# A change to a kernel

A Trainium2 kernel in raw Bass for eight cores. Each change is traced through the code before it is run; then its result is given, and at the end why.

## The inputs

From the reference program:

~~~python
D_MODEL = 1024
BATCH = 1
SEQ = 512
DEPTH = 1
GRID_W = 64
CTX_LEN = 256
N_HEADS = 8
QK_NOPE_DIM = 128
ROPE_DIM = 64
V_HEAD_DIM = 128
QK_HEAD_DIM = QK_NOPE_DIM + ROPE_DIM
Q_LORA_RANK = 256
KV_LORA_RANK = 128
ROPE_BASE = 10000.0
ATTN_SCALE = QK_HEAD_DIM ** -0.5
Q_BLOCK = 128
POOL_WINDOWS = (2, 4, 8, 16)
POOL_GROUPS = 4
POOL_WIDTH = D_MODEL
POOL_GROUP_DIM = POOL_WIDTH // POOL_GROUPS
N_BRANCHES = 2
KV_IN = KV_LORA_RANK + ROPE_DIM
Q_OFF = KV_IN
POOL_OFF = Q_OFF + Q_LORA_RANK
GATE_OFF = POOL_OFF + POOL_WIDTH
IN_WIDTH = GATE_OFF + N_BRANCHES * D_MODEL
PEER_HEADS = 8
N_KEYS = 128
N_EXPERTS = N_KEYS * N_KEYS
PEER_QDIM = 256
PEER_HALF = PEER_QDIM // 2
PEER_TOPK = 16
TOKEN_CHUNK = 128
EPS = 1e-6
kernel_name = "hybrid_mla_pool_peer_dit_block"
_drawn_inputs = setup_inputs
def setup_inputs(seed: int = 0) -> dict:
    key = jax.random.key(seed)
    ks = jax.random.split(key, 22)
    f32 = jnp.float32
    def nrm(k, shape, scale):
        return jax.random.normal(k, shape, f32) * scale
    def gain(k, shape):
        return 1.0 + 0.1 * jax.random.normal(k, shape, f32)
    return {
        "x": nrm(ks[0], (BATCH, SEQ, D_MODEL), 1.0),
        "c": nrm(ks[1], (BATCH, D_MODEL), 1.0),
        "ctx": nrm(ks[2], (BATCH, CTX_LEN, D_MODEL), 1.0),
        "c_ctx": nrm(ks[3], (D_MODEL,), 1.0),
        "w_ada": nrm(ks[4], (DEPTH, D_MODEL, 6 * D_MODEL), 0.5 * D_MODEL ** -0.5),
        "b_ada": nrm(ks[5], (DEPTH, 6 * D_MODEL), 0.01),
        "g_mix_pre": gain(ks[6], (DEPTH, D_MODEL)),
        "g_mix_post": gain(ks[7], (DEPTH, D_MODEL)),
        "g_ffn_pre": gain(ks[8], (DEPTH, D_MODEL)),
        "g_ffn_post": gain(ks[9], (DEPTH, D_MODEL)),
        "w_in": nrm(ks[10], (DEPTH, D_MODEL, IN_WIDTH), D_MODEL ** -0.5),
        "g_q_lora": gain(ks[11], (DEPTH, Q_LORA_RANK)),
        "w_uq": nrm(ks[12], (DEPTH, Q_LORA_RANK, N_HEADS * QK_HEAD_DIM), Q_LORA_RANK ** -0.5),
        "g_kv_lora": gain(ks[13], (DEPTH, KV_LORA_RANK)),
        "w_ukv": nrm(ks[14], (DEPTH, KV_LORA_RANK, N_HEADS * (QK_NOPE_DIM + V_HEAD_DIM)), KV_LORA_RANK ** -0.5),
        "w_pool": nrm(ks[15], (DEPTH, POOL_GROUPS, POOL_GROUP_DIM, POOL_GROUP_DIM), POOL_GROUP_DIM ** -0.5),
        "pool_scale": gain(ks[16], (DEPTH, POOL_WIDTH)),
        "w_out": nrm(ks[17], (DEPTH, D_MODEL, D_MODEL), D_MODEL ** -0.5),
        "peer_wq": nrm(ks[18], (DEPTH, D_MODEL, PEER_HEADS * PEER_QDIM), D_MODEL ** -0.5),
        "peer_keys": nrm(ks[19], (DEPTH, 2, N_KEYS, PEER_HALF), PEER_HALF ** -0.5),
        "peer_u": nrm(ks[20], (DEPTH, N_EXPERTS, D_MODEL), D_MODEL ** -0.5),
        "peer_v": nrm(ks[21], (DEPTH, N_EXPERTS, D_MODEL), D_MODEL ** -0.5),
    }
def setup_inputs(seed=0):
    import zlib
    import numpy as np
    out = dict(_drawn_inputs(seed))
    spreads = {}
    factors = {'g_q_lora': 3.154}
    for name, (base, spread) in spreads.items():
        noise = np.random.default_rng([zlib.crc32(name.encode()), seed]).standard_normal(out[name].shape)
        drawn = base * np.exp(spread * noise) if base else spread * noise
        out[name] = __import__('jax').numpy.asarray(drawn.astype(out[name].dtype))
    for name, factor in factors.items():
        out[name] = (out[name] * factor).astype(out[name].dtype)
    return out
~~~

## The kernel

This version passes the check below. Parts that the changes do not touch are left out, as marked.

~~~python
import concourse.bass as bass
from concourse import mybir
from contextlib import ExitStack
F32 = mybir.dt.float32
U32 = mybir.dt.uint32
ALU = mybir.AluOpType
ACT = mybir.ActivationFunctionType
AX = mybir.AxisListType
CORES = 8
P = 128
D = 1024
KC = D // P
T = 512
C = 256
KEYS = T + C
KT = KEYS // P
LT = T // P
OWN = T // CORES
PAD = 8
SPAN = OWN + 2 * PAD
MINE = slice(PAD, PAD + OWN)
H = 8
LAT = 128
ROPE = 64
KV_W = LAT + ROPE
QDIM = 192
SCALE = float(QDIM) ** -0.5
WINDOWS = (2, 4, 8, 16)
PH = 8
HG = PH // 2
NK = 128
TOPK = 16
SLOTS = HG * TOPK
EPS = 1e-6
CHUNK = 2 * D
QUARTER = P // 4
LOWEST = -3.0e38
COLS = {"b_ada": 48, "g_mix_pre": KC, "g_mix_post": KC, "g_ffn_pre": KC, "g_ffn_post": KC,
        "g_q": 2, "g_kv": 1, "eps": 1, "quarter": 2}
COL_AT = {}
# ... lines 41 to 44 left out
NCOLS = _n
TABLES = {"rot_cos": LT * ROPE // 2, "rot_sin": LT * ROPE, "rot_q": 3 * ROPE // 2}
TAB_AT = {}
# ... lines 48 to 51 left out
NTAB = _n
SAME = {"iota": TOPK, "inv_count": len(WINDOWS) * OWN, "inside": SPAN}
SAME_AT = {}
# ... lines 55 to 58 left out
NSAME = _n
NROWS = P + D // 2 + NSAME
_ORDER = ("ada_mix*8 w_lora w_gate*2 uq*2 ada_rows uk w_gate*2 ada_rows w_gate*2 ada_rows w_gate*2 ada_rows "
          "ada_rows w_poolx*2 ada_rows w_poolx*2 ada_rows uv w_pool ada_rows w_out*2 ada_rows w_out*2 ada_rows*3 wq*8 "
          "ada_rows*4")
def _stream():
    seen, stream = {}, []
    for item in _ORDER.split():
        name, _, n = item.partition("*")
        for _ in range(int(n or 1)):
            stream.append((name, seen.get(name, 0), "dve" if name == "ada_rows" else "pe"))
            seen[name] = seen.get(name, 0) + 1
    return stream
STREAM = _stream()
AT = {(n, i): at for at, (n, i, _) in enumerate(STREAM)}
ROUTE_BEFORE = [0, 4, 16, 32]
AT_ONCE = SLOTS - 6
def _use_count(at):
    return sum(1 for _, _, e in STREAM[:at + 1] if e == STREAM[at][2])
class Steps:
    def __init__(self, eng, sem):
        self.eng, self.sem, self.n = eng, sem, 0
    def add(self, ins):
        ins.then_inc(self.sem, 1)
        self.n = self.n + 1
    def sync(self):
        self.eng.wait_ge(self.sem, self.n)
    def link(self, ins):
        self.add(ins)
        self.sync()
def build(nc, a, out):
    ctx = ExitStack()
    with ctx:
        arena_bytes = nc.sbuf_bytes_remaining // 64 * 64
        ctx.enter_context(nc.sbuf_tensor("arena", [P, arena_bytes // 4], F32))
        base = nc.sbuf_base - arena_bytes
        class Region:
            def __init__(self, at):
                self.at = at
            def __call__(self, name, shape, dt=F32):
                n = 4
                for s in shape[1:]:
                    n *= s
                n = (n + 31) // 32 * 32
                assert self.at + n <= arena_bytes, (name, self.at + n, arena_bytes)
                t = nc.alloc_sbuf_tensor_at(name, list(shape), dt, offset=base + self.at)
                self.at += n
                return t
        sb = Region(0)
        ident = sb("ident", [P, P])
        ones = sb("ones", [P, P])
# ... lines 110 to 149 left out
        EARLY = sb.at
        x_t = sb("x_t", [P, KC, KEYS])
        LATE_END = sb.at
        START = sb.at
        w_kv = sb("w_kv", [P, KC, KV_W])
        w_kva = sb("w_kva", [P, KC, 2, KV_W])
        START_END = sb.at
# ... lines 157 to 159 left out
        x_std = sb("x_std", [P, KEYS])
        mod_row_start = sb.at
        mod_row = [sb(f"mod_row{b}", [P, 2 * P]) for b in range(2)]
        x_rs = sb("x_rs", [P, KT])
# ... lines 164 to 166 left out
        kv_start = sb.at
        kv_sb = sb("kv_sb", [P, KT, KV_W])
        rot_a = sb("rot_a", [P, LT, ROPE])
        rot_b = sb("rot_b", [P, LT, ROPE])
        krd = sb("krd", [P, KT, 2, ROPE])
        kv_end = sb.at
        ckvn = sb("ckvn", [P, KT, LAT])
        ckv_t = sb("ckv_t", [P, KEYS])
        kr_t = sb("kr_t", [P, KEYS])
        cq_tok = sb("cq_tok", [P, P])
        cq_sq = sb("cq_sq", [P, 2, OWN])
        cqn = sb("cqn", [P, 2, OWN])
        qr_swap = sb("qr_swap", [P, H // 2, ROPE])
        qr = sb("qr", [P, 2, P])
        p_t_start = sb.at
        p_t = sb("p_t", [P, KT, H * OWN])
        mrg_tok = sb("mrg_tok", [P, D // 2])
        RING_AT = sb.at
        sb = Region(p_t_start)
        sq_x = [sb(f"sq_x{b}", [P, KEYS]) for b in range(2)]
        same_rows = sb("same_rows", [P, NROWS])
        assert sb.at <= RING_AT
        sb = Region(silu_bc_start)
        qn = sb("qn", [P, H * OWN])
        q_lat = sb("q_lat", [P, H * OWN])
        assert sb.at <= x_std_start
        qn_tok = sb("qn_tok", [P, H // 2 * P])
        qr_tok = sb("qr_tok", [P, H // 2, ROPE])
        assert sb.at <= mod_row_start
        o_lat = Region(mod_row_start)("o_lat", [P, H * OWN])
        sb = Region(START)
        prob = [sb(f"prob{b}", [P, KEYS]) for b in range(4)]
        gates = sb("gates", [P, 2, D // 2])
        mrg = sb("mrg", [P, KC, OWN])
        assert sb.at <= START_END
        sb = Region(kv_start)
# ... lines 203 to 207 left out
        sb = Region(EARLY)
# ... lines 209 to 212 left out
        sb = Region(EARLY)
# ... lines 214 to 235 left out
        sb = Region(RING_AT)
        RING = (arena_bytes - RING_AT) // (4 * CHUNK)
        ring = [sb(f"ring{b}", [P, CHUNK]) for b in range(RING)]
        ps = ctx.enter_context(nc.psum_tensor("ps", [P, 8, 512], F32))
        def bank(n, w=512):
            return ps[:, n, 0:w]
        def banks2(n, w):
            return ps[:, n:n + 2, :].rearrange("p a b -> p (a b)")[:, 0:w]
        def tiles(n, w=OWN):
            return ps[:, n, 0:KC * w].rearrange("p (k t) -> p k t", t=w)
        def col(name, n=0):
            return cols[:, COL_AT[name] + n:COL_AT[name] + n + 1]
        def colv(name):
            return cols[:, COL_AT[name]:COL_AT[name] + COLS[name]]
        def table(name):
            return tab[:, TAB_AT[name]:TAB_AT[name] + TABLES[name]]
        def alike(name):
            return same[:, SAME_AT[name]:SAME_AT[name] + SAME[name]]
        def chunk(name, i, parts):
            w = a[name].shape[2]
            return ring[AT[name, i] % RING][:, 0:w].rearrange("p (a b) -> p a b", a=parts)
        def sem(name):
            return ctx.enter_context(nc.semaphore(name))
        rows_loaded, rows_spread, rows_copied = map(sem, ("rows_loaded", "rows_spread", "rows_copied"))
        silu_cleared, ident_ready, fold_ready = map(sem, ("silu_cleared", "ident_ready", "fold_ready"))
        cond_in, cols_in, table_in, keys_in, kv_w_in = map(
            sem, ("cond_in", "cols_in", "table_in", "keys_in", "kv_w_in"))
        x_in = [sem(f"x_in{i}") for i in range(4)]
        ring_in = [sem(f"ring_in{b}") for b in range(RING)]
        rows_in = [sem(f"rows_in{b}") for b in range(RING)]
        pe_used, dve_used, v_used = sem("pe_used"), sem("dve_used"), sem("v_used")
        dve_step, act_step, pool_step = sem("dve_step"), sem("act_step"), sem("pool_step")
        ones_ready, silu_ready, silu_row_done = map(
            sem, ("ones_ready", "silu_ready", "silu_row_done"))
        silu_spread, silu_row_ready = sem("silu_spread"), sem("silu_row_ready")
        sq_ready, sq_used, x_std_ready, xn_ready = map(sem, ("sq_ready", "sq_used", "x_std_ready", "xn_ready"))
        x_std_turned, w_kva_ready = sem("x_std_turned"), sem("w_kva_ready")
        shift_kv_done, shift_kv_ready = sem("shift_kv_done"), sem("shift_kv_ready")
        x_sum_done, x_part_ready = sem("x_sum_done"), sem("x_part_ready")
        mod_rows_ready, mod_done = sem("mod_rows_ready"), sem("mod_done")
        mod_copied, a_mix_ready, h_ready = map(sem, ("mod_copied", "a_mix_ready", "h_ready"))
        kv_done, kv_copied, kv_std_ready, ckvn_ready, kr_ready = map(
            sem, ("kv_done", "kv_copied", "kv_std_ready", "ckvn_ready", "kr_ready"))
        ckv_turned, kr_turned, ckv_t_ready, kr_t_ready = map(
            sem, ("ckv_turned", "kr_turned", "ckv_t_ready", "kr_t_ready"))
        cq_tok_ready, cq_turned = sem("cq_tok_ready"), sem("cq_turned")
        cq_sq_ready, cq_sum_done, cq_std_ready, cqn_ready = map(
            sem, ("cq_sq_ready", "cq_sum_done", "cq_std_ready", "cqn_ready"))
        qn_tok_ready, qr_tok_ready, q_heads_turned = map(sem, ("qn_tok_ready", "qr_tok_ready", "q_heads_turned"))
        qn_ready, qr_ready, q_lat_ready = sem("qn_ready"), sem("qr_ready"), sem("q_lat_ready")
        s_done, max_ready, exp_ready, prob_ready = map(sem, ("s_done", "max_ready", "exp_ready", "prob_ready"))
        pt_turned, pt_even, pt_odd = sem("pt_turned"), sem("pt_even"), sem("pt_odd")
        o_lat_done, o_lat_ready = sem("o_lat_done"), sem("o_lat_ready")
        h_pool_ready, pool_tok_ready, pool_turned, pooled_ready = map(
            sem, ("h_pool_ready", "pool_tok_ready", "pool_turned", "pooled_ready"))
        gates_ready, gp_ready, mrg_tok_ready, mrg_turned, mrg_ready = map(
            sem, ("gates_ready", "gp_ready", "mrg_tok_ready", "mrg_turned", "mrg_ready"))
        y_tok_ready, y_turned = sem("y_tok_ready"), sem("y_turned")
# ... lines 294 to 307 left out
        NCH = len(STREAM)
        def wait_free(eng, at):
            before = at - RING
            if before < 0:
                return
            if before >= NCH:
                eng.wait_ge(v_used, before - NCH + 1)
            else:
                eng.wait_ge(pe_used if STREAM[before][2] == "pe" else dve_used, _use_count(before))
        def wait_chunk(eng, name, i):
            at = AT[name, i]
            eng.wait_ge(ring_in[at % RING], 16 * (at // RING + 1))
        def wait_used(eng, name, i):
            eng.wait_ge(pe_used, _use_count(AT[name, i]))
        block = ctx.enter_context(nc.Block())
        @block.sync
        def _(sp):
            for at, (name, i, _) in enumerate(STREAM):
                if at < 4:
                    sp.dma_start(x_t[:, 2 * at:2 * at + 2, :].rearrange("p k t -> p (k t)"), a["x_t"][at]).then_inc(x_in[at], 16)
                if at == 1:
                    sp.dma_start(w_kv[:, :, :], a["w_kv"]).then_inc(kv_w_in, 16)
                wait_free(sp, at)
                w = a[name].shape[2]
                sp.dma_start(ring[at % RING][:, 0:w], a[name][i]).then_inc(ring_in[at % RING], 16)
            for n in range(2):
                w = slice(n * D // 4, (n + 1) * D // 4)
                sp.wait_ge(out_ready, n + 1)
                sp.dma_start(out[:, w], x_mid_tok[:, w]).then_inc(out_stored, 16)
            sp.wait_ge(out_stored, 32)
        @block.gpsimd
        def _(pool):
            step = Steps(pool, pool_step)
            g = nc.gpsimd
            g.memset(ones[:, :], 1.0).then_inc(ones_ready, 1)
            pool.wait_ge(ones_ready, 1)
            g.affine_select(ident[:, :], ones[:, :], pattern=[[-1, P]], compare_op=ALU.is_equal, fill=0.0, base=0,
                            channel_multiplier=1).then_inc(ident_ready, 1)
            g.memset(silu[:, :, :], 0.0).then_inc(silu_cleared, 1)
            for i in range(4):
                pool.wait_ge(x_in[i], 16)
            step.link(g.tensor_copy(x_own[:, :, :], x_t[:, :, MINE]))
            pool.wait_ge(rows_copied, 1)
            pool.wait_ge(h_ready, KC)
            pool.wait_ge(kv_done, 1)
            inside = alike("inside").unsqueeze(1).to_broadcast([P, KC, SPAN])
            inv = alike("inv_count").rearrange("p (g t) -> p g t", t=OWN)
            step.link(g.tensor_tensor(h_in[:, :, :], h_own[:, :, :], inside, ALU.mult))
            step.link(g.tensor_tensor(win[0][:, :, 1:SPAN], h_in[:, :, 0:SPAN - 1], h_in[:, :, 1:SPAN], ALU.add))
            lo, hi, sh, cur = 1, SPAN, 1, 0
            for n in range(len(WINDOWS)):
                step.link(g.tensor_tensor(h_pool[:, n, :, :], win[cur][:, :, MINE],
                                          inv[:, n, :].unsqueeze(1).to_broadcast([P, KC, OWN]), ALU.mult))
                g.tensor_tensor(h_pool[:, n, :, :], h_pool[:, n, :, :], h_in[:, :, MINE],
                                ALU.subtract).then_inc(h_pool_ready, 1)
                if n < len(WINDOWS) - 1:
                    nl, nh = lo + sh, hi - sh
                    step.link(g.tensor_tensor(win[1 - cur][:, :, nl:nh], win[cur][:, :, nl - sh:nh - sh],
                                              win[cur][:, :, nl + sh:nh + sh], ALU.add))
                    lo, hi, sh, cur = nl, nh, 2 * sh, 1 - cur
            pool.wait_ge(gates_ready, 2)
            pool.wait_ge(rows_copied, 2)
            g.tensor_tensor(gates[:, 1, :], gates[:, 1, :], scale_row[:, :], ALU.mult).then_inc(gp_ready, 1)
            for s in range(SLOTS):
                at = NCH + s
                if s == SLOTS // 2:
                    pool.wait_ge(gcol_ready, 1)
                    g.tensor_tensor(gcol_diag[:, :, :], ident[:, :].unsqueeze(1).to_broadcast([P, KC, P]),
                                    gcol_ffn[:, :].unsqueeze(2).to_broadcast([P, KC, P]), ALU.mult).then_inc(gdiag_ready, 1)
                if s % 8 == 0:
                    pool.wait_ge(idx_ready, s // 8 + 1)
                wait_free(pool, at)
                if s == SLOTS - 1:
                    break
                g.indirect_dma_start(out=ring[at % RING][:, :], out_offset=None, in_=a["experts"],
                                     in_offset=bass.IndirectOffsetOnAxis(ap=idx[:, s:s + 1], axis=0),
                                     ).then_inc(rows_in[s % RING], 16)
            halves = a["experts"].rearrange("e (t d) -> (e t) d", t=2)
            pool.wait_ge(idx_last_ready, 2)
            for n, rows_of in enumerate((rows_in[s % RING], v_last_in)):
                g.indirect_dma_start(out=ring[at % RING][:, n * D:(n + 1) * D], out_offset=None, in_=halves,
                                     in_offset=bass.IndirectOffsetOnAxis(ap=idx_last[n][:, :], axis=0),
                                     ).then_inc(rows_of, 16)
        @block.scalar
        def _(act):
# ... lines 393 to 397 left out
            act.wait_ge(ones_ready, 1)
            f(spare[:, 0:1], ones[:, 0:1], ACT.Silu)
            act.wait_ge(cond_in, 16)
            act.wait_ge(silu_cleared, 1)
            f(silu[:, :, 0:2], cond[:, :, :], ACT.Silu).then_inc(silu_ready, 1)
            f(spare[:, 1:2], ones[:, 0:1], ACT.Sqrt)
            def square(k):
                act.wait_ge(x_in[k // 2], 16)
                if k >= 2:
                    act.wait_ge(sq_used, k - 1)
                f(sq_x[k % 2][:, :], x_t[:, k, :], ACT.Square).then_inc(sq_ready, 1)
            def mod_copy(k):
                wait_used(act, "ada_mix", k)
                if k >= 2:
                    act.wait_ge(mod_done, k - 1)
                f(mod_row[k % 2][:, :], bank(5 + k % 2, 2 * P), ACT.Copy).then_inc(mod_rows_ready, 1)
            def modulate(k):
                act.wait_ge(xn_ready, 1)
                act.wait_ge(a_mix_ready, k + 1)
                f(h_own[:, k, :], h_own[:, k, :], ACT.Identity, scale=a_mix[:, k, 0:1],
                  bias=modc[:, k, 0, 0:1]).then_inc(h_ready, 1)
            act.wait_ge(rows_spread, 1)
            f(same[:, :], bank(7, NSAME), ACT.Copy).then_inc(rows_copied, 1)
            f(scale_row[:, :], bank(4), ACT.Copy).then_inc(rows_copied, 1)
            square(0)
            square(1)
            act.wait_ge(cols_in, 16)
            for k in range(KC):
                mod_copy(k)
                if k < 3:
                    square(2 * k + 2)
                    square(2 * k + 3)
                if k == 2:
                    act.dma_start(tab[:, :], a["tab"]).then_inc(table_in, 16)
                    act.dma_start(keys[:, :, :], a["keys"]).then_inc(keys_in, 16)
                if k == 3:
                    act.wait_ge(sq_used, KC)
                    f(x_std[:, :], banks2(0, KEYS), ACT.Copy).then_inc(x_part_ready, 1)
                if k == 4:
                    act.wait_ge(x_sum_done, 1)
                    f(x_std[:, :], banks2(0, KEYS), ACT.Sqrt, scale=1.0 / (QUARTER * D),
                      bias=col("eps")).then_inc(x_std_ready, 1)
                if k >= 5:
                    modulate(2 * k - 10)
                    modulate(2 * k - 9)
            modulate(KC - 2)
            modulate(KC - 1)
            act.wait_ge(shift_kv_done, 1)
            for at in (0, QUARTER):
                f(shift_kv[at:at + 1, 0:LAT], ps[at:at + 1, 2, 2 * KV_W:2 * KV_W + LAT], ACT.Copy).then_inc(shift_kv_ready, 1)
                f(shift_kv[at:at + 1, LAT:], ps[at:at + 1, 3, 2 * KV_W:2 * KV_W + ROPE], ACT.Copy).then_inc(shift_kv_ready, 1)
            wait_used(act, "w_lora", 0)
            f(cq_tok[:, :], bank(0, P), ACT.Copy).then_inc(cq_tok_ready, 1)
            act.wait_ge(cq_turned, 1)
            f(cq_sq[:, :, :], bank(1, 2 * OWN).rearrange("p (a t) -> p a t", t=OWN), ACT.Square).then_inc(cq_sq_ready, 1)
            for t in range(KT):
                act.wait_ge(kv_copied, t // 2 + 1)
                step.add(f(prob[0][:, t * LAT:(t + 1) * LAT], kv_sb[:, t, 0:LAT], ACT.Square, accum_out=kv_ss[:, t:t + 1]))
            act.wait_ge(cq_sum_done, 1)
            f(tok_std[:, :], bank(7, OWN), ACT.Sqrt, scale=0.5 / P, bias=col("eps")).then_inc(cq_std_ready, 1)
            step.sync()
            f(kv_std[:, :], kv_ss[:, :], ACT.Sqrt, scale=1.0 / LAT, bias=col("eps")).then_inc(kv_std_ready, 1)
            act.wait_ge(ckv_turned, 1)
            f(ckv_t[:, :], banks2(2, KEYS), ACT.Copy).then_inc(ckv_t_ready, 1)
            wait_used(act, "uq", 1)
            f(qn_tok[:, :], bank(0), ACT.Copy).then_inc(qn_tok_ready, 1)
            act.wait_ge(q_heads_turned, 1)
            f(qn[:, :], bank(2), ACT.Copy).then_inc(qn_ready, 1)
            def prob_exp(qt):
                act.wait_ge(max_ready, qt + 1)
                f(prob[qt][:, :], banks2(2 * (qt % 2), KEYS), ACT.Exp, bias=nmax[:, qt:qt + 1],
                  accum_out=rsum[:, qt:qt + 1]).then_inc(exp_ready, 1)
            def pt_copy(qt):
                act.wait_ge(pt_turned, qt + 1)
                f(p_t[:, :, qt * P:(qt + 1) * P], banks2(4, KEYS).rearrange("p (k q) -> p k q", q=P),
                  ACT.Copy).then_inc(pt_even, 1)
            prob_exp(0)
            prob_exp(1)
# ... lines 476 to 482 left out
            wait_used(act, "w_poolx", 3)
            f(pool_tok[:, :], bank(6), ACT.Copy).then_inc(pool_tok_ready, 1)
            act.wait_ge(pool_turned, 1)
            f(pooled[:, :, :], tiles(7), ACT.Copy).then_inc(pooled_ready, 1)
            act.wait_ge(mrg_turned, 1)
            f(mrg[:, :, :], tiles(3), ACT.Copy).then_inc(mrg_ready, 1)
            wait_used(act, "w_out", 3)
            f(y_tok[:, :], bank(4), ACT.Copy).then_inc(y_tok_ready, 1)
            act.wait_ge(y_turned, 1)
            f(y_sq[:, :, :], tiles(5), ACT.Square).then_inc(y_sq_ready, 1)
            act.wait_ge(y_sum_done, 1)
            f(tok_std[:, :], bank(6, OWN), ACT.Sqrt, scale=1.0 / D, bias=col("eps")).then_inc(y_std_ready, 1)
            act.wait_ge(x_mid_ready, 1)
            f(y_sq[:, :, :], x_mid[:, :, :], ACT.Square).then_inc(xm_sq_ready, 1)
            act.wait_ge(xm_sum_done, 1)
            f(tok_std[:, :], bank(7, OWN), ACT.Sqrt, scale=1.0 / D, bias=col("eps")).then_inc(xm_std_ready, 1)
            def route_copies(hg):
                wait_used(act, "wq", 2 * hg + 1)
                f(q_tok[hg % 2][:, :, :], bank(2 + hg % 2, 2 * P).rearrange("p (a t) -> p a t", t=P),
                  ACT.Copy).then_inc(q_tok_ready, 1)
                act.wait_ge(q_turned, hg + 1)
                f(q_t[hg % 2][:, :, :], bank(4 + hg % 2, 2 * P).rearrange("p (a t) -> p a t", t=P),
                  ACT.Copy).then_inc(q_t_ready, 1)
                act.wait_ge(sc_done, hg + 1)
                f(s_sb[hg][:, :, :], bank(6 + hg % 2, 2 * NK).rearrange("p (a n) -> p a n", n=NK),
                  ACT.Copy).then_inc(sc_copied, 1)
            def gate_e(hg):
                act.wait_ge(logits_ready, hg + 1)
                f(gate[:, hg, :], gate[:, hg, :], ACT.Exp, accum_out=gsum[:, hg:hg + 1]).then_inc(gate_exp, 1)
            route_copies(0)
            act.wait_ge(hf_turned, 1)
            f(hf_tok[:, :], banks2(0, D), ACT.Copy).then_inc(hf_tok_ready, 1)
            route_copies(1)
            route_copies(2)
            route_copies(3)
            for s in range(SLOTS):
# ... lines 519 to 522 left out
                if s == SLOTS - 8:
                    act.wait_ge(final_rows_done, 1)
                    f(x_mid_tok[:, :], bank(4), ACT.Copy).then_inc(final_rows_ready, 1)
                    f(gcol_row[:, :], bank(5), ACT.Copy).then_inc(final_rows_ready, 1)
            f(spare[:, 2:3], col("eps"), ACT.Sqrt)
            act.wait_ge(v_used, SLOTS)
            f(y_sq.rearrange("p k t -> p (k t)"), bank(2), ACT.Square, accum_out=o_ss[:, :]).then_inc(o_sq_ready, 1)
            act.wait_ge(o_sum_done, 1)
            f(o_std[:, :], bank(3, 1), ACT.Sqrt, scale=1.0 / D, bias=col("eps")).then_inc(o_std_ready, 1)
        @block.vector
        def _(dve):
# ... lines 534 to 536 left out
            def per_token(t):
                return t.unsqueeze(1).to_broadcast([P, KC, OWN])
            def per_feature(t):
                return t.unsqueeze(2).to_broadcast([P, KC, OWN])
            dve.wait_ge(silu_ready, 1)
            v.tensor_copy(silu_bc[:, :, :], silu[:, :, 0:1].to_broadcast([P, KC, P])).then_inc(silu_spread, 1)
            dve.wait_ge(ident_ready, 1)
            for n in range(2):
                v.tensor_tensor(fold[:, n * OWN:(n + 1) * OWN], ident[:, 0:OWN], ident[:, OWN:2 * OWN],
                                ALU.add).then_inc(fold_ready, 1)
            dve.wait_ge(silu_row_done, 1)
            v.tensor_copy(silu_row[:, :], banks2(2, D)).then_inc(silu_row_ready, 1)
            dve.wait_ge(cols_in, 16)
            for k in range(KC):
                dve.wait_ge(mod_done, k + 1)
                both = bada[:, 0:2 * KC].rearrange("p (w k) -> p w k", w=2)[:, :, k:k + 1].to_broadcast([P, 2, 2])
                v.tensor_tensor(modc[:, k, :, :], ps[:, 7, 0:4].rearrange("p (w s) -> p w s", w=2),
                                both, ALU.add).then_inc(mod_copied, 1)
                dve.wait_ge(mod_copied, k + 1)
                v.tensor_scalar(a_mix[:, k, :], modc[:, k, 1, :], 1.0, col("g_mix_pre", k),
                                ALU.add, ALU.mult).then_inc(a_mix_ready, 1)
                dve.wait_ge(a_mix_ready, k + 1)
                dve.wait_ge(kv_w_in, 16)
                for s in range(2):
                    v.tensor_scalar(w_kva[:, k, s, :], w_kv[:, k, :], a_mix[:, k, s:s + 1], None,
                                    ALU.mult).then_inc(w_kva_ready, 1)
                if k == 4:
                    dve.wait_ge(x_std_ready, 1)
                    step.link(v.reciprocal(own_rs[:, :], x_std[:, 0:SPAN]))
                    dve.wait_ge(x_std_turned, 1)
                    step.add(v.reciprocal(x_rs[:, :], ps[:, 1, C:C + KT]))
                    v.tensor_tensor(h_own[:, :, :], x_t[:, :, 0:SPAN], own_rs[:, :].unsqueeze(1).to_broadcast([P, KC, SPAN]),
                                    ALU.mult).then_inc(xn_ready, 1)
            step.link(v.tensor_scalar(gq_scaled[:, :], colv("g_q"), SCALE, None, ALU.mult))
            def mod_rows(i):
                if i == 0:
                    dve.wait_ge(silu_row_ready, 1)
                wait_chunk(dve, "ada_rows", i)
                rows = chunk("ada_rows", i, 2)
                for n in range(2):
                    m = 2 * i + n
                    ins = v.scalar_tensor_tensor(out=rows[:, n, :], in0=rows[:, n, :], scalar=1.0, in1=silu_row[:, :],
                                                 op0=ALU.mult, op1=ALU.mult, accum_out=modf_raw[:, m:m + 1])
                    if n == 0:
                        step.add(ins)
                    else:
                        ins.then_inc(dve_used, 1)
            def mod_vector(n):
                dve.wait_ge(dve_used, 4 * n + 4)
                step.sync()
                at = slice(n * KC, (n + 1) * KC)
                step.link(v.tensor_tensor(modf[:, at], modf_raw[:, at], bada[:, (2 + n) * KC:(3 + n) * KC], ALU.add))
                return modf[:, at]
            dve.wait_ge(kv_done, 1)
            for n in range(KT // 2):
                v.tensor_tensor(kv_sb[:, 2 * n:2 * n + 2, :], bank(2 + n, 2 * KV_W).rearrange("p (a w) -> p a w", w=KV_W),
                                x_rs[:, 2 * n:2 * n + 2].unsqueeze(2).to_broadcast([P, 2, KV_W]),
                                ALU.mult).then_inc(kv_copied, 1)
            dve.wait_ge(kv_copied, KT // 2)
            dve.wait_ge(table_in, 16)
            cos = table("rot_cos").rearrange("p (t a f) -> p t a f", a=2, f=ROPE // 4)
            sin = table("rot_sin").rearrange("p (t r) -> p t r", r=ROPE)
            def pairs(t):
                return t.rearrange("p t (a h f) -> p t a h f", a=2, h=2)
# ... lines 601 to 607 left out
            dve.wait_ge(kv_std_ready, 1)
            step.link(v.reciprocal(kv_rs[:, :], kv_std[:, :]))
            v.tensor_tensor(ckvn[:, :, :], kv_sb[:, :, 0:LAT], kv_rs[:, :].unsqueeze(2).to_broadcast([P, KT, LAT]),
                            ALU.mult).then_inc(ckvn_ready, 1)
# ... lines 612 to 619 left out
            dve.wait_ge(kr_turned, 1)
            v.tensor_copy(kr_t[:, :], banks2(4, KEYS)).then_inc(kr_t_ready, 1)
            mod_rows(0)
            wait_used(dve, "uq", 1)
# ... lines 624 to 636 left out
            wait_used(dve, "uk", 0)
            v.tensor_scalar(q_lat[:, :], bank(0), col("g_kv"), None, ALU.mult).then_inc(q_lat_ready, 1)
            def row_max(qt):
                dve.wait_ge(s_done, qt // 2 + 1)
                v.tensor_reduce(nmax[:, qt:qt + 1], banks2(2 * (qt % 2), KEYS), AX.X, ALU.max,
                                negate=True).then_inc(max_ready, 1)
            def norm_rows(qt):
                dve.wait_ge(exp_ready, qt + 1)
                step.link(v.reciprocal(rinv[:, qt:qt + 1], rsum[:, qt:qt + 1]))
                v.tensor_scalar(prob[qt][:, :], prob[qt][:, :], rinv[:, qt:qt + 1], None, ALU.mult).then_inc(prob_ready, 1)
            def pt_copy(qt):
                dve.wait_ge(pt_turned, qt + 1)
                v.tensor_copy(p_t[:, :, qt * P:(qt + 1) * P],
                              banks2(4, KEYS).rearrange("p (k q) -> p k q", q=P)).then_inc(pt_odd, 1)
            row_max(0)
            row_max(1)
# ... lines 653 to 663 left out
            dve.wait_ge(o_lat_done, 1)
            v.tensor_scalar(o_lat[:, :], bank(0), col("g_kv"), None, ALU.mult).then_inc(o_lat_ready, 1)
            for i in range(4, 7):
                mod_rows(i)
# ... lines 668 to 748 left out
            def gate_norm(hg):
                dve.wait_ge(gate_exp, hg + 1)
                step.link(v.reciprocal(grec[:, hg:hg + 1], gsum[:, hg:hg + 1]))
                step.link(v.tensor_scalar(gate[:, hg, :], gate[:, hg, :], grec[:, hg:hg + 1], None, ALU.mult))
            def expert_dot(s):
                dve.wait_ge(rows_in[s % RING], 16 * (s // RING + 1))
                u = ring[(NCH + s) % RING][:, 0:D]
                v.scalar_tensor_tensor(out=u, in0=u, scalar=1.0, in1=hf_tok[:, :], op0=ALU.mult, op1=ALU.mult,
                                       accum_out=dot[:, s:s + 1]).then_inc(dot_ready, 1)
            def expert_weight(s):
                dve.wait_ge(gelu_ready, s + 1)
                if s >= 4:
                    dve.wait_ge(v_used, s - 3)
                v.tensor_scalar(diag[s % 4][:, :], fold[:, 0:OWN], gel[:, s:s + 1], gate[:, s // TOPK, s % TOPK:s % TOPK + 1],
                                ALU.mult, ALU.mult).then_inc(diag_ready, 1)
# ... lines 764 to 787 left out
            dve.wait_ge(o_std_ready, 1)
            step.link(v.reciprocal(o_rs[:, :], o_std[:, :]))
            for n in range(2):
                w = slice(n * D // 4, (n + 1) * D // 4)
                v.scalar_tensor_tensor(out=x_mid_tok[:, w], in0=gcol_row[:, w], scalar=o_rs[:, :], in1=x_mid_tok[:, w],
                                       op0=ALU.mult, op1=ALU.add).then_inc(out_ready, 1)
        @block.tensor
        def _(pe):
            mm = nc.tensor.matmul
            def products(dst, weights, moving, n=KC):
                for k in range(n):
                    ins = mm(dst, weights(k), moving(k), start=(k == 0), stop=(k == n - 1))
                return ins
            def token_sums(dst, sq):
                return products(dst, lambda k: ones[:, :], lambda k: sq[:, k, :])
            def square_sums(k):
                pe.wait_ge(sq_ready, k + 1)
                q = slice((k % 4) * QUARTER, (k % 4 + 1) * QUARTER)
                mm(ps[q, 0, :], ones[:, q], sq_x[k % 2][:, 0:T], start=(k < 4), stop=(k >= 4), tile_position=(0, q.start))
                mm(ps[q, 1, 0:C], ones[:, q], sq_x[k % 2][:, T:KEYS], start=(k < 4), stop=(k >= 4),
                   tile_position=(0, q.start)).then_inc(sq_used, 1)
            def square_totals():
                pe.wait_ge(x_part_ready, 1)
                mm(bank(0), ones[:, :], x_std[:, 0:T], start=True, stop=True)
                mm(bank(1, C), ones[:, :], x_std[:, T:KEYS], start=True, stop=True).then_inc(x_sum_done, 1)
            def turn_x_std():
                pe.wait_ge(x_std_ready, 1)
                for t in range(KT):
                    ins = mm(ps[:, 1, C + t:C + t + 1], x_std[0:1, t * P:(t + 1) * P], ones[0:1, 0:1], start=True, stop=True)
                ins.then_inc(x_std_turned, 1)
            def mix_mod(k):
                wait_chunk(pe, "ada_mix", k)
                if k >= 2:
                    pe.wait_ge(mod_rows_ready, k - 1)
                w = chunk("ada_mix", k, KC)
                for j in range(KC):
                    q = slice((j % 4) * QUARTER, (j % 4 + 1) * QUARTER)
                    ins = mm(ps[q, 5 + k % 2, 0:2 * P], silu[:, j, :], w[:, j, :], start=(j < 4), stop=(j >= 4),
                             tile_position=(0, q.start))
                ins.then_inc(pe_used, 1)
            def mix_mod_turn(k):
                pe.wait_ge(mod_rows_ready, k + 1)
                if k >= 1:
                    pe.wait_ge(mod_copied, k)
                for n in range(2):
                    ins = mm(ps[:, 7, 2 * n:2 * n + 2], mod_row[k % 2][:, n * P:(n + 1) * P], colv("quarter"),
                             start=True, stop=True)
                ins.then_inc(mod_done, 1)
            def kv_product(k):
                pe.wait_ge(w_kva_ready, 2 * k + 2)
                for t in range(KT):
                    mm(ps[:, 2 + t // 2, (t % 2) * KV_W:(t % 2 + 1) * KV_W], x_t[:, k, t * P:(t + 1) * P],
                       w_kva[:, k, int(t >= LT), :], start=(k == 0 and t % 2 == 0), stop=False, skip_group_check=True)
                for s, at in enumerate((0, QUARTER)):
                    for bank_n, w in ((2, slice(0, LAT)), (3, slice(LAT, KV_W))):
                        ins = mm(ps[at:at + 1, bank_n, 2 * KV_W:2 * KV_W + w.stop - w.start], modc[:, k, 0, s:s + 1],
                                 w_kv[:, k, w], start=False, stop=False, skip_group_check=True, tile_position=(0, at))
                return ins
            def kv_shift():
                pe.wait_ge(shift_kv_ready, 4)
                for t in range(KT):
                    at = 0 if t < LT else QUARTER
                    ins = mm(ps[:, 2 + t // 2, (t % 2) * KV_W:(t % 2 + 1) * KV_W], x_std[at:at + 1, t * P:(t + 1) * P],
                             shift_kv[at:at + 1, :], start=False, stop=True, skip_group_check=True, tile_position=(at, 0))
                return ins
            pe.wait_ge(ones_ready, 1)
            pe.wait_ge(rows_loaded, 16)
            mm(bank(7, NSAME), ones[0:1, :], same_rows[0:1, P + D // 2:], start=True, stop=True)
            mm(bank(4), same_rows[0:2, 0:P], same_rows[0:2, P:P + D // 2], start=True, stop=True).then_inc(rows_spread, 1)
            pe.wait_ge(silu_spread, 1)
            pe.wait_ge(ident_ready, 1)
            for k in range(KC):
                ins = mm(ps[:, 2 + k // 4, (k % 4) * P:(k % 4 + 1) * P], silu_bc[:, k, :], ident[:, :], start=True, stop=True)
            ins.then_inc(silu_row_done, 1)
            square_sums(0)
            square_sums(1)
            pe.wait_ge(silu_ready, 1)
            pe.wait_ge(cols_in, 16)
            pe.wait_ge(rows_copied, 2)
            for k in range(KC):
                mix_mod(k)
                if k == 2:
                    pe.wait_ge(silu_row_ready, 1)
                if k >= 2:
                    kv_product(k - 2)
                mix_mod_turn(k)
                if k < 3:
                    square_sums(2 * k + 2)
                    square_sums(2 * k + 3)
                if k == 3:
                    square_totals()
                if k == 4:
                    turn_x_std()
            kv_product(KC - 2)
            kv_product(KC - 1).then_inc(shift_kv_done, 1)
            def project(name, i, bank_n, at, tokens):
                wait_chunk(pe, name, i)
                w = chunk(name, i, KC)
                for k in range(KC):
                    for half in range(2):
                        ins = mm(ps[half * OWN:(half + 1) * OWN, bank_n, at:at + P], tokens(k), w[:, k, half * P:(half + 1) * P],
                                 start=(k == 0), stop=(k == KC - 1), tile_position=(0, half * OWN))
                ins.then_inc(pe_used, 1)
            def turn_tiles(dst, src, n):
                for i in range(n):
                    ins = nc.tensor.transpose(dst[:, i * P:(i + 1) * P], src[:, i * P:(i + 1) * P], ident[:, :])
                return ins
            def own(k):
                return h_own[:, k, MINE]
            def pool_tiles(i):
                pe.wait_ge(h_pool_ready, i + 1)
                project("w_poolx", i, 6, i * P, lambda k: h_pool[:, i, k, :])
            def gate_tiles(i):
                project("w_gate", i, 6 + i // 4, (i % 4) * P, own)
            pe.wait_ge(h_ready, KC)
            project("w_lora", 0, 0, 0, own)
            kv_shift().then_inc(kv_done, 1)
            pe.wait_ge(cq_tok_ready, 1)
            turn_tiles(bank(1, P), cq_tok, 1).then_inc(cq_turned, 1)
            gate_tiles(0)
            pe.wait_ge(cq_sq_ready, 1)
            products(bank(7, OWN), lambda k: ones[:, :], lambda k: cq_sq[:, k, :], 2).then_inc(cq_sum_done, 1)
            gate_tiles(1)
            pe.wait_ge(ckvn_ready, 1)
            for t in range(KT):
                ins = nc.tensor.transpose(banks2(2, KEYS)[:, t * P:(t + 1) * P], ckvn[:, t, :], ident[:, :])
            ins.then_inc(ckv_turned, 1)
            pe.wait_ge(kr_ready, 4)
            for t in range(KT):
                ins = nc.tensor.transpose(banks2(4, KEYS)[:, t * P:(t + 1) * P],
                                          krd[:, t, :, :].rearrange("p a r -> p (a r)"), ident[:, :])
            ins.then_inc(kr_turned, 1)
# ... lines 920 to 922 left out
            w_half = H // 2 * QDIM
            for b, ws in ((0, slice(0, H // 2 * P)), (1, slice(H // 2 * P, w_half))):
                for k in range(2):
                    for half in range(2):
# ... lines 927 to 946 left out
                def parts(qt):
                    return [(bank(2 * (qt % 2) + b, ks.stop - ks.start), ks) for b, ks in ((0, slice(0, T)), (1, slice(T, KEYS)))]
# ... lines 949 to 957 left out
            def turn(qt):
                pe.wait_ge(prob_ready, qt + 1)
                if qt >= 1:
                    pe.wait_ge(pt_odd if qt % 2 == 0 else pt_even, (qt + 1) // 2)
                for t in range(KT):
                    ins = nc.tensor.transpose(banks2(4, KEYS)[:, t * P:(t + 1) * P], prob[qt][:, t * P:(t + 1) * P], ident[:, :])
                ins.then_inc(pt_turned, 1)
# ... lines 965 to 981 left out
            pe.wait_ge(pt_odd, 2)
            products(bank(0), lambda t: ckvn[:, t, :], lambda t: p_t[:, t, :], KT).then_inc(o_lat_done, 1)
            pe.wait_ge(gates_ready, 1)
            for i in range(4):
# ... lines 986 to 1015 left out
            pe.wait_ge(xm_part_ready, 1)
            mm(bank(7, OWN), ones[:, :], xm_part[:, :], start=True, stop=True).then_inc(xm_sum_done, 1)
            pe.wait_ge(keys_in, 16)
            pe.wait_ge(hf_ready, 2)
# ... lines 1020 to 1059 left out
            pe.wait_ge(o_sq_ready, 1)
            mm(bank(3, 1), fold[:, :], o_ss[:, :], start=True, stop=True).then_inc(o_sum_done, 1)
def _order(core):
    import numpy as np
    lo, hi = core * OWN - PAD, (core + 1) * OWN + PAD
    span = [t % T for t in range(lo, hi)]
    rest = [t for t in range(T) if t not in set(span)]
    inside = np.array([0 <= t < T for t in range(lo, hi)], np.float32)
    return np.array(span + rest), inside
def _tables(core):
# ... lines 1070 to 1080 left out
    tabs = {
        "rot_cos": cos.reshape(LT, P, ROPE // 2).transpose(1, 0, 2).reshape(P, -1),
        "rot_sin": sin.reshape(LT, P, ROPE).transpose(1, 0, 2).reshape(P, -1),
        "rot_q": np.tile(np.concatenate([cos[MINE], sin[MINE]], axis=1), (2, 1)),
# ... lines 1085 to 1091 left out
    def chunks(w):
        n = w.shape[1] // 256
        return w.reshape(KC, P, n, 256).transpose(2, 1, 0, 3).reshape(n, P, KC * 256)
    def vec(t):
        return t.reshape(-1, P).T
# ... lines 1097 to 1125 left out
    scale = pool_scale[0].reshape(4, 2, P).transpose(1, 0, 2).reshape(2, D // 2)
    own = []
    for core in range(CORES):
# ... lines 1129 to 1135 left out
def kernel(**inputs):
# ... lines 1137 to 1144 left out
    for name, w in maps[0].items():
        aps[name[3:]] = nc.dram_tensor(name, w.shape, _mybir.dt.from_np(w.dtype), kind="ExternalInput").ap()
    out = nc.dram_tensor("out_0", (P, D // 2), _mybir.dt.float32, kind="ExternalOutput").ap()
# ... lines 1148 to 1152 left out
~~~

## The check

Each version is built for the chip and then run in the instruction-level simulator with its race detector on. The run must end, and the outputs must be finite and agree with the reference within bounds. A version can fail by a data race, a semaphore race, a deadlock, NaN or inf, wrong values, a read of memory that it has not written, or a refusal by the build. The simulator fills memory that was never written with NaN and refuses most reads of bytes that still belong to an earlier tile.

## Change 1, to the kernel above

~~~diff
--- before.py
+++ after.py
@@ -71,6 +71,7 @@
     return stream
 STREAM = _stream()
 AT = {(n, i): at for at, (n, i, _) in enumerate(STREAM)}
+X_BEFORE = [1, 2, 4, 6]
 ROUTE_BEFORE = [0, 4, 16, 32]
 AT_ONCE = SLOTS - 6
 def _use_count(at):
@@ -184,6 +185,7 @@
         RING_AT = sb.at
         sb = Region(p_t_start)
         sq_x = [sb(f"sq_x{b}", [P, KEYS]) for b in range(2)]
+        sq_all = sb("sq_all", [P, KEYS])
         same_rows = sb("same_rows", [P, NROWS])
         assert sb.at <= RING_AT
         sb = Region(silu_bc_start)
@@ -268,10 +270,10 @@
         ones_ready, silu_ready, silu_row_done = map(
             sem, ("ones_ready", "silu_ready", "silu_row_done"))
         silu_spread, silu_row_ready = sem("silu_spread"), sem("silu_row_ready")
-        sq_ready, sq_used, x_std_ready, xn_ready = map(sem, ("sq_ready", "sq_used", "x_std_ready", "xn_ready"))
+        sq_ready, sq_added, x_std_ready, xn_ready = map(sem, ("sq_ready", "sq_added", "x_std_ready", "xn_ready"))
         x_std_turned, w_kva_ready = sem("x_std_turned"), sem("w_kva_ready")
         shift_kv_done, shift_kv_ready = sem("shift_kv_done"), sem("shift_kv_ready")
-        x_sum_done, x_part_ready = sem("x_sum_done"), sem("x_part_ready")
+        x_sum_done = sem("x_sum_done")
         mod_rows_ready, mod_done = sem("mod_rows_ready"), sem("mod_done")
         mod_copied, a_mix_ready, h_ready = map(sem, ("mod_copied", "a_mix_ready", "h_ready"))
         kv_done, kv_copied, kv_std_ready, ckvn_ready, kr_ready = map(
@@ -323,10 +325,11 @@
         @block.sync
         def _(sp):
             for at, (name, i, _) in enumerate(STREAM):
-                if at < 4:
-                    sp.dma_start(x_t[:, 2 * at:2 * at + 2, :].rearrange("p k t -> p (k t)"), a["x_t"][at]).then_inc(x_in[at], 16)
                 if at == 1:
                     sp.dma_start(w_kv[:, :, :], a["w_kv"]).then_inc(kv_w_in, 16)
+                if at in X_BEFORE:
+                    b = X_BEFORE.index(at)
+                    sp.dma_start(x_t[:, 2 * b:2 * b + 2, :].rearrange("p k t -> p (k t)"), a["x_t"][b]).then_inc(x_in[b], 16)
                 wait_free(sp, at)
                 w = a[name].shape[2]
                 sp.dma_start(ring[at % RING][:, 0:w], a[name][i]).then_inc(ring_in[at % RING], 16)
@@ -404,7 +407,7 @@
             def square(k):
                 act.wait_ge(x_in[k // 2], 16)
                 if k >= 2:
-                    act.wait_ge(sq_used, k - 1)
+                    act.wait_ge(sq_added, max(k - 1, 2))
                 f(sq_x[k % 2][:, :], x_t[:, k, :], ACT.Square).then_inc(sq_ready, 1)
             def mod_copy(k):
                 wait_used(act, "ada_mix", k)
@@ -419,29 +422,21 @@
             act.wait_ge(rows_spread, 1)
             f(same[:, :], bank(7, NSAME), ACT.Copy).then_inc(rows_copied, 1)
             f(scale_row[:, :], bank(4), ACT.Copy).then_inc(rows_copied, 1)
-            square(0)
-            square(1)
             act.wait_ge(cols_in, 16)
             for k in range(KC):
                 mod_copy(k)
-                if k < 3:
-                    square(2 * k + 2)
-                    square(2 * k + 3)
                 if k == 2:
                     act.dma_start(tab[:, :], a["tab"]).then_inc(table_in, 16)
                     act.dma_start(keys[:, :, :], a["keys"]).then_inc(keys_in, 16)
-                if k == 3:
-                    act.wait_ge(sq_used, KC)
-                    f(x_std[:, :], banks2(0, KEYS), ACT.Copy).then_inc(x_part_ready, 1)
-                if k == 4:
+                if k + 1 in X_BEFORE:
+                    b = X_BEFORE.index(k + 1)
+                    square(2 * b)
+                    square(2 * b + 1)
+                if k == KC - 2:
                     act.wait_ge(x_sum_done, 1)
-                    f(x_std[:, :], banks2(0, KEYS), ACT.Sqrt, scale=1.0 / (QUARTER * D),
-                      bias=col("eps")).then_inc(x_std_ready, 1)
-                if k >= 5:
-                    modulate(2 * k - 10)
-                    modulate(2 * k - 9)
-            modulate(KC - 2)
-            modulate(KC - 1)
+                    f(x_std[:, :], banks2(0, KEYS), ACT.Sqrt, scale=1.0 / D, bias=col("eps")).then_inc(x_std_ready, 1)
+            for k in range(KC):
+                modulate(k)
             act.wait_ge(shift_kv_done, 1)
             for at in (0, QUARTER):
                 f(shift_kv[at:at + 1, 0:LAT], ps[at:at + 1, 2, 2 * KV_W:2 * KV_W + LAT], ACT.Copy).then_inc(shift_kv_ready, 1)
@@ -546,6 +541,13 @@
                                 ALU.add).then_inc(fold_ready, 1)
             dve.wait_ge(silu_row_done, 1)
             v.tensor_copy(silu_row[:, :], banks2(2, D)).then_inc(silu_row_ready, 1)
+            def add_squares(k):
+                dve.wait_ge(sq_ready, k + 1)
+                if k == 1:
+                    v.tensor_tensor(sq_all[:, :], sq_x[0][:, :], sq_x[1][:, :], ALU.add).then_inc(sq_added, 2)
+                else:
+                    dve.wait_ge(sq_added, k)
+                    v.tensor_tensor(sq_all[:, :], sq_all[:, :], sq_x[k % 2][:, :], ALU.add).then_inc(sq_added, 1)
             dve.wait_ge(cols_in, 16)
             for k in range(KC):
                 dve.wait_ge(mod_done, k + 1)
@@ -560,13 +562,18 @@
                 for s in range(2):
                     v.tensor_scalar(w_kva[:, k, s, :], w_kv[:, k, :], a_mix[:, k, s:s + 1], None,
                                     ALU.mult).then_inc(w_kva_ready, 1)
-                if k == 4:
+                if k + 1 in X_BEFORE:
+                    b = X_BEFORE.index(k + 1)
+                    if b:
+                        add_squares(2 * b)
+                    add_squares(2 * b + 1)
+                if k == KC - 2:
                     dve.wait_ge(x_std_ready, 1)
                     step.link(v.reciprocal(own_rs[:, :], x_std[:, 0:SPAN]))
-                    dve.wait_ge(x_std_turned, 1)
-                    step.add(v.reciprocal(x_rs[:, :], ps[:, 1, C:C + KT]))
                     v.tensor_tensor(h_own[:, :, :], x_t[:, :, 0:SPAN], own_rs[:, :].unsqueeze(1).to_broadcast([P, KC, SPAN]),
                                     ALU.mult).then_inc(xn_ready, 1)
+            dve.wait_ge(x_std_turned, 1)
+            step.add(v.reciprocal(x_rs[:, :], ps[:, 1, C:C + KT]))
             step.link(v.tensor_scalar(gq_scaled[:, :], colv("g_q"), SCALE, None, ALU.mult))
             def mod_rows(i):
                 if i == 0:
@@ -800,16 +807,10 @@
                 return ins
             def token_sums(dst, sq):
                 return products(dst, lambda k: ones[:, :], lambda k: sq[:, k, :])
-            def square_sums(k):
-                pe.wait_ge(sq_ready, k + 1)
-                q = slice((k % 4) * QUARTER, (k % 4 + 1) * QUARTER)
-                mm(ps[q, 0, :], ones[:, q], sq_x[k % 2][:, 0:T], start=(k < 4), stop=(k >= 4), tile_position=(0, q.start))
-                mm(ps[q, 1, 0:C], ones[:, q], sq_x[k % 2][:, T:KEYS], start=(k < 4), stop=(k >= 4),
-                   tile_position=(0, q.start)).then_inc(sq_used, 1)
             def square_totals():
-                pe.wait_ge(x_part_ready, 1)
-                mm(bank(0), ones[:, :], x_std[:, 0:T], start=True, stop=True)
-                mm(bank(1, C), ones[:, :], x_std[:, T:KEYS], start=True, stop=True).then_inc(x_sum_done, 1)
+                pe.wait_ge(sq_added, KC)
+                mm(bank(0), ones[:, :], sq_all[:, 0:T], start=True, stop=True)
+                mm(bank(1, C), ones[:, :], sq_all[:, T:KEYS], start=True, stop=True).then_inc(x_sum_done, 1)
             def turn_x_std():
                 pe.wait_ge(x_std_ready, 1)
                 for t in range(KT):
@@ -859,26 +860,22 @@
             for k in range(KC):
                 ins = mm(ps[:, 2 + k // 4, (k % 4) * P:(k % 4 + 1) * P], silu_bc[:, k, :], ident[:, :], start=True, stop=True)
             ins.then_inc(silu_row_done, 1)
-            square_sums(0)
-            square_sums(1)
             pe.wait_ge(silu_ready, 1)
             pe.wait_ge(cols_in, 16)
             pe.wait_ge(rows_copied, 2)
             for k in range(KC):
                 mix_mod(k)
-                if k == 2:
+                if k == KC - 2:
+                    square_totals()
+                if k == KC - 1:
+                    turn_x_std()
+                if k == 1:
                     pe.wait_ge(silu_row_ready, 1)
-                if k >= 2:
-                    kv_product(k - 2)
+                if k >= 1:
+                    if k % 2:
+                        pe.wait_ge(x_in[k // 2], 16)
+                    kv_product(k - 1)
                 mix_mod_turn(k)
-                if k < 3:
-                    square_sums(2 * k + 2)
-                    square_sums(2 * k + 3)
-                if k == 3:
-                    square_totals()
-                if k == 4:
-                    turn_x_std()
-            kv_product(KC - 2)
             kv_product(KC - 1).then_inc(shift_kv_done, 1)
             def project(name, i, bank_n, at, tokens):
                 wait_chunk(pe, name, i)
~~~

### Trace

1. Hunks in order.
- `X_BEFORE = [1, 2, 4, 6]`: stream positions for the four x_t loads.
- `sq_all` [P, 768] is added after `sq_x`; `same_rows` moves up by 3072 bytes.
- Semaphores: `sq_used` and `x_part_ready` go, `sq_added` comes.
- SP: the x_t loads move to positions 1, 2, 4, 6, and `w_kv` now precedes them.
- ACT: squares move into k = 0, 1, 3, 5; the Sqrt from banks 0-1 sits at k = 6; all `modulate` calls come after the loop.
- DVE: `add_squares` is added; `own_rs` and `h_own` sit at k = 6; the `x_rs` read of bank 1 moves behind the loop.
- PE: `square_sums` is removed; totals over `sq_all` at k = 6, `turn_x_std` at k = 7; `kv_product(k - 1)` in trip k with `x_in` waits on odd k.

2. Space. `sq_x` takes 6144 bytes and `sq_all` 3072. NSAME is 16 + 256 + 80 = 352, so NROWS is 992 and `same_rows` takes 3968. The sum is 13184. `RING_AT` is p_t 12288 + mrg_tok 2048 = 14336 above the same start. The assert holds. `p_t` and `mrg_tok` are written long after the last read of these bytes.

3. Does the square buffer recycle safely? `add_squares(1)` reads both buffers after `sq_ready` 2 and raises `sq_added` by 2; `add_squares(k)` leaves it at k + 1. `square(2)` and `square(3)` wait for 2. `square(4)` waits for 3, reached by add 2, which read buffer 0. `square(7)` waits for 6, reached by add 5, which read buffer 1. `add_squares(k)` waits for k before it reads `sq_all`, so the read-after-write on DVE has its semaphore. All increments come from one engine in a chain. The increment of 2 is unusual: the Trainium skill's overview speaks of compute semaphores rising by 1. Whether the builder refuses 2 is not shown, so it stays a small risk.

4. Does the new order deadlock?
- Trip 0: PE `mix_mod(0)`, ACT `mod_copy(0)`, PE turn, DVE writes `w_kva` 0 (`w_kva_ready` 2), then add 1 after ACT's squares 0 and 1.
- Trip 1: PE waits `x_in[0]`, and `kv_product(0)` waits 2, met. `mod_copied` 1 is met. ACT squares 2 and 3 need `sq_added` 2, met in DVE trip 0.
- Trip 3: PE waits `x_in[1]` and `w_kva_ready` 6, from DVE trip 2, which follows adds 2 and 3.
- Trip 5: `x_in[2]`, `w_kva_ready` 10; ACT squares 6 and 7 need 5 and 6, given in DVE trip 3.
- Trip 6: `square_totals` waits `sq_added` 8, given at the end of DVE trip 5, which needs `mod_done` 6 from PE trip 5. ACT has `mod_copy(6)` open since `mix_mod(6)` precedes the totals, then gets `x_sum_done`.
- Trip 7: `turn_x_std` waits `x_std_ready`, given by ACT in trip 6. `kv_product(6)` waits 14, given by DVE trip 6 before its wait for `x_std_ready`. `mod_copy(7)` needs `pe_used` 8, already given.
No cycle appears. SP's `wait_free` ahead of position 6 only waits on ada_mix chunks whose use does not need `x_in[3]` for any RING of at least 2: `x_in[3]` is first needed by PE through the squares of trip 5 and the totals of trip 6, after `mix_mod(5)`.

5. Are x_t bytes present at each read? `kv_product(2b)` and `(2b + 1)` run in trips 2b + 1 and 2b + 2, behind `wait_ge(x_in[b])` in trip 2b + 1. ACT's square waits the same semaphore. DVE's `h_own` reads x_t after `x_std_ready`, which follows `sq_added` 8 and all eight squares. Closed.

6. PSUM ahead of the new positions. `kv_product(0)` starts banks 2, 3 and 4 in trip 1. `silu_row_ready` is now waited at `k == 1`, before it, and `rows_copied` 2 frees bank 4. Banks 0 and 1 have no earlier printed user, and `square_totals` writes both whole ranges with start. ACT reads them and gives `x_std_ready`, and only then does PE write bank 1 columns 256 to 261. Closed.

7. Values. Ones times `sq_all` sums 128 partitions of eight added squares, i.e. 1024 terms, and the scale is 1/D. The old factor of QUARTER came from summing all 32 copies of each quarter. The new scale matches.

8. Who follows the moved read of bank 1? DVE now executes, after trip 7: `dve.wait_ge(x_std_turned, 1)` and `step.add(v.reciprocal(x_rs[:, :], ps[:, 1, C:C + KT]))`. In the old text this stood before the `h_own` multiply that gave `xn_ready`; ACT's `modulate` waited on that and PE's `wait_ge(h_ready, KC)` on ACT. The DVE queue is strict FIFO, so the read was finished before PE left that wait.
Now `xn_ready` is given in trip 6, ahead of the read. The next PE write into bank 1 is `turn_tiles(bank(1, P), cq_tok, 1)`. Its waits are:
- `h_ready` 8: ACT, which needs `xn_ready` and `a_mix_ready` 8, both given by DVE instructions older than the read.
- `w_kva_ready` 16 in `kv_product(7)`: also older than the read.
- `shift_kv_ready` 4: ACT copies after PE's `shift_kv_done`.
- `cq_tok_ready`: ACT, after PE's `w_lora` use.
None is given by the read or by a later DVE instruction. `dve_step` is waited by DVE only in the printed lines, and `kv_copied` by ACT only after `cq_sq`.

9. Does that count, with different columns? The transpose writes columns 0 to 127 and the read takes 256 to 261, on the same partitions. The Trainium skill's PSUM page says TensorE writing and VectorE reading the same bank × quadrant at once collide even at disjoint columns, and that guarding must be by bank. ACT's `cq_sq` read of bank 1 is likewise unordered with the DVE read. The chain w_lora, shift copies, `cq_tok` copy takes much longer than one small reciprocal, so a real overlap is unlikely, but nothing in the code orders the two.

10. Does any byte overlap follow? Part of the query projection is left out, but PE first waits `ckvn_ready`, a DVE result that depends on `x_rs`. So the bytes of columns 256 to 261 are safe; only the bank is exposed. `x_rs` itself reaches its reader through the `step.link` on `gq_scaled`, which waits for the whole step count.

11. Weighing. Space, counts, trip order, x_t arrival and scaling all hold. What remains is the bank 1 read of `x_rs`, which lost its order against the `cq_tok` transpose when `xn_ready` moved ahead of it. A detector working by bank and by semaphore order should report it; one working by bytes or actual overlap would not. The increment by 2 is a smaller risk. The forecast is a race on PSUM bank 1.

Verdict before the run: it fails with a data race (chance of passing: 35 in 100).

### Result

The version failed with a data race.

~~~text
PsumBankConflict: PSUM bank conflict (core 0): PE WRITE(ps) and the earlier DVE READ(ps) both use PSUM bank 1, partitions 0-31, and nothing orders them: the earlier instruction is DVE instruction #46 and engine PE is only synchronized with DVE instructions through #45.
Prior Instruction I-1018 : DVE Reciprocal wait:S[x_std_turned]>=1 out=[dt.float32@x_rs_101_set:[[6, 128], [1, 6]]] in=[dt.float32@ps_set+768:[[4096, 128], [1, 6]]]  update:S[dve_step]++1
Current Instruction I-1991 :  PE Matmult wait:S[cq_tok_ready]>=1 out=[dt.float32@ps_set+512:[[4096, 128], [1, 128]]] in=[dt.float32@ident_49_set:[[128, 128], [1, 128]], dt.float32@cq_tok_112_set:[[128, 128], [1, 128]]] start_tensor_calc=True stop_tensor_calc=True is_transpose=True tile_size=(128, 128) tile_position=(0, 0)  update:S[cq_turned]++1
~~~

## Trying a fix

Steps 8 and 9 found this: DVE #46 is the `x_rs` Reciprocal (offset 768 bytes, columns 256 on in bank 1), PE's write is the `cq_tok` transpose, and PE knows DVE through #45. The repair tried here gives the read a count that PE awaits.

~~~diff
--- before.py
+++ after.py
@@ -274,5 +274,5 @@
         x_std_turned, w_kva_ready = sem("x_std_turned"), sem("w_kva_ready")
         shift_kv_done, shift_kv_ready = sem("shift_kv_done"), sem("shift_kv_ready")
-        x_sum_done = sem("x_sum_done")
+        x_sum_done, x_rs_ready = sem("x_sum_done"), sem("x_rs_ready")
         mod_rows_ready, mod_done = sem("mod_rows_ready"), sem("mod_done")
         mod_copied, a_mix_ready, h_ready = map(sem, ("mod_copied", "a_mix_ready", "h_ready"))
@@ -574,5 +574,5 @@
                                     ALU.mult).then_inc(xn_ready, 1)
             dve.wait_ge(x_std_turned, 1)
-            step.add(v.reciprocal(x_rs[:, :], ps[:, 1, C:C + KT]))
+            v.reciprocal(x_rs[:, :], ps[:, 1, C:C + KT]).then_inc(x_rs_ready, 1)
             step.link(v.tensor_scalar(gq_scaled[:, :], colv("g_q"), SCALE, None, ALU.mult))
             def mod_rows(i):
@@ -596,4 +596,5 @@
                 return modf[:, at]
             dve.wait_ge(kv_done, 1)
+            dve.wait_ge(x_rs_ready, 1)
             for n in range(KT // 2):
                 v.tensor_tensor(kv_sb[:, 2 * n:2 * n + 2, :], bank(2 + n, 2 * KV_W).rearrange("p (a w) -> p a w", w=KV_W),
@@ -901,4 +902,5 @@
             kv_shift().then_inc(kv_done, 1)
             pe.wait_ge(cq_tok_ready, 1)
+            pe.wait_ge(x_rs_ready, 1)
             turn_tiles(bank(1, P), cq_tok, 1).then_inc(cq_turned, 1)
             gate_tiles(0)
~~~

PE now starts the transpose only after the bank 1 read, and ACT's `cq_sq` read follows through `cq_turned`. The read needs only `x_std_turned` and `mod_done` 8, both given earlier by PE, so no cycle forms. DVE's own reader of `x_rs` gets its wait. The semaphore total equals that of the original kernel. A second hidden fault is the remaining risk, and it looks small. Chance of passing: 92 in 100.

The patched version passed the check.

The pass confirms that PE's wait orders the bank 1 read before the transpose, without deadlock; the patched version was not run on a chip. The patch cures the fault and keeps change 1 whole. The `kv_sb` product's extra wait was not tested alone. Two slips in the try. "offset 768 bytes" should be 768 elements, 512 for bank 1 plus 256. "The read needs only" leaves out DVE's earlier waits in queue order, such as `sq_ready` and `x_std_ready` from ACT and `kv_w_in` from a DMA; none of them depends on the transpose, so no cycle forms all the same.

## Why change 1 failed

The rule comes from the message, which works by bank and by semaphore order: PE may not write bank 1 until it is ordered after the DVE read there on the same partitions, whatever the columns. In the kernel that passed, the read stood at `k == 4` before the `h_own` multiply that gives `xn_ready`, so PE's wait for `h_ready` 8, through ACT's `modulate`, ordered PE behind it. PE's waits for `w_kva_ready` 12 to 16, counts that DVE gave in trips 5 to 7, did so too. Change 1 puts the read behind the loop, past the increments of both `xn_ready` and `w_kva_ready` 16, and no later DVE count is awaited before the transpose.

By the Trainium skill's PSUM page such accesses collide on a chip if they meet in time, at disjoint columns too. Whether they meet was not run.

The trace in hindsight. Step 8 decided it, by listing PE's last waits before the `cq_tok` transpose and finding none given by the read (it leaves out the wait for the `w_lora` chunk, which a DMA gives and which does not order the read either); step 9 supplied the bank rule. Step 11 names only `xn_ready`; had the read stayed in trip 6 behind the `h_own` multiply, `w_kva_ready` 16 would still have ordered it, so its move behind the loop was needed too. One slip, without effect: step 5 says "run in trips 2b + 1 and 2b + 2", but for b = 3 the second is `kv_product(7)`, which runs after the loop, since the last trip is 7. The space sum (13184 against 14336), the `sq_added` counts and the 1024-term mean all recount correctly. The result settles the doubt whether the detector goes by bank or by bytes: by bank. The patched version's pass settles that the build and check accept `.then_inc(sq_added, 2)`, and that no deadlock or wrong scale was hidden. Step 9's "real overlap is unlikely" rests on estimated timing (not run).

To carry over. When a PSUM access moves later on its engine past increments that other engines wait for, list the next access to that bank on the same partitions by each other engine. Check that some wait at or before it depends, directly or through other engines, on the moved access or on a later compute instruction or drain of its engine, even where the columns are disjoint.
